# A change to a kernel

A Trainium2 kernel in raw Bass. Each change is traced through the code before it is run; then its result is given, and at the end why.

## The inputs

From the reference program:

~~~python
D_MODEL = 1024
BATCH = 1
SEQ = 1024
DEPTH = 2
DEC_BATCH = 1
DEC_SEQ = 32
PAST_LEN = 256
CHUNK = 64
N_AB_LAYERS = (DEPTH + 1) // 2
N_C_LAYERS = DEPTH // 2
A_WIDTH = D_MODEL // 2
B_WIDTH = D_MODEL // 2
B_GROUPS = 8
B_HEAD_DIM = B_WIDTH // B_GROUPS
GMLP_CHUNK = 128
CONV_A_WIDTH = 31
C_WIDTH = D_MODEL
CONV_C_WIDTH = 3
D_FF = 2816
CONV_F_WIDTH = 3
EPS = 1e-6
kernel_name = "hybrid_streaming_conv_gmlp_encoder_step"
_drawn_inputs = setup_inputs
def setup_inputs(seed: int = 0) -> dict:
    key = jax.random.key(seed)
    ks = jax.random.split(key, 24)
    nrm = jax.random.normal
    f32 = jnp.float32
    d = D_MODEL
    return {
        "x_prompt": nrm(ks[0], (BATCH, SEQ, d), f32),
        "x_sample": nrm(ks[1], (DEC_BATCH, DEC_SEQ, d), f32),
        "state_conv_a": 0.5 * nrm(ks[2], (N_AB_LAYERS, DEC_BATCH, CONV_A_WIDTH - 1, A_WIDTH), f32),
        "state_conv_c": nrm(ks[3], (N_C_LAYERS, DEC_BATCH, CONV_C_WIDTH - 1, C_WIDTH), f32),
        "state_ffn": nrm(ks[4], (DEPTH, DEC_BATCH, CONV_F_WIDTH - 1, D_FF), f32),
        "norm_mix": 1.0 + 0.05 * nrm(ks[5], (DEPTH, d), f32),
        "norm_ffn": 1.0 + 0.05 * nrm(ks[6], (DEPTH, d), f32),
        "norm_final": 1.0 + 0.05 * nrm(ks[7], (d,), f32),
        "w_in_ab": nrm(ks[8], (N_AB_LAYERS, d, 2 * A_WIDTH + 2 * B_WIDTH), f32) * d ** -0.5,
        "conv_a_w": nrm(ks[9], (N_AB_LAYERS, CONV_A_WIDTH, A_WIDTH), f32) * CONV_A_WIDTH ** -0.5,
        "conv_a_b": 0.02 * nrm(ks[10], (N_AB_LAYERS, A_WIDTH), f32),
        "ln_a_g": 1.0 + 0.05 * nrm(ks[11], (N_AB_LAYERS, A_WIDTH), f32),
        "ln_a_b": 0.02 * nrm(ks[12], (N_AB_LAYERS, A_WIDTH), f32),
        "ln_v_g": 1.0 + 0.05 * nrm(ks[13], (N_AB_LAYERS, B_WIDTH), f32),
        "ln_v_b": 0.02 * nrm(ks[14], (N_AB_LAYERS, B_WIDTH), f32),
        "ws_b": nrm(ks[15], (N_AB_LAYERS, B_GROUPS, GMLP_CHUNK, GMLP_CHUNK), f32) * GMLP_CHUNK ** -0.5,
        "bs_b": 1.0 + 0.05 * nrm(ks[16], (N_AB_LAYERS, B_GROUPS, GMLP_CHUNK), f32),
        "w_out_ab": nrm(ks[17], (N_AB_LAYERS, A_WIDTH + B_WIDTH, d), f32) * (A_WIDTH + B_WIDTH) ** -0.5,
        "w_in_c": nrm(ks[18], (N_C_LAYERS, d, 3 * C_WIDTH), f32) * d ** -0.5,
        "conv_c_w": nrm(ks[19], (N_C_LAYERS, CONV_C_WIDTH, C_WIDTH), f32) * CONV_C_WIDTH ** -0.5,
        "w_out_c": nrm(ks[20], (N_C_LAYERS, C_WIDTH, d), f32) * C_WIDTH ** -0.5,
        "w_up": nrm(ks[21], (DEPTH, d, 2 * D_FF), f32) * d ** -0.5,
        "conv_f_w": nrm(ks[22], (DEPTH, CONV_F_WIDTH, D_FF), f32) * CONV_F_WIDTH ** -0.5,
        "w_down": nrm(ks[23], (DEPTH, D_FF, d), f32) * D_FF ** -0.5,
    }
def setup_inputs(seed=0):
    import zlib
    import numpy as np
    out = dict(_drawn_inputs(seed))
    spreads = {}
    factors = {'conv_a_b': 2.819, 'ln_a_b': 5.895, 'ln_v_b': 3.01}
    for name, (base, spread) in spreads.items():
        noise = np.random.default_rng([zlib.crc32(name.encode()), seed]).standard_normal(out[name].shape)
        drawn = base * np.exp(spread * noise) if base else spread * noise
        out[name] = __import__('jax').numpy.asarray(drawn.astype(out[name].dtype))
    for name, factor in factors.items():
        out[name] = (out[name] * factor).astype(out[name].dtype)
    return out
~~~

## The kernel

This version passes the check below. Parts that the changes do not touch are left out, as marked.

~~~python
import numpy as np
import concourse.bass as bass
from concourse import mybir
from contextlib import ExitStack
F32 = mybir.dt.float32
F32R = mybir.dt.float32r
ALU = mybir.AluOpType
ACT = mybir.ActivationFunctionType
P = 128
D = 1024
SEQ = 1024
DEC = 32
DFF = 2816
AW = 512
TAPS_A = 31
EPS = 1e-6
KD = D // P
SAMPLE = SEQ
COLS = SEQ + DEC
CUTS = (0, 352, 704, COLS)
CH = CUTS[1]
# ... lines 22 to 24 left out
ROW_TILES = 9
# ... lines 26 to 28 left out
HA = TAPS_A - 1
A_COLS = HA + SEQ + HA + DEC
AO_COLS = A_COLS - HA
AO_SAMPLE = SEQ + HA
POOL_TAPS = 10
DVE_TAPS = TAPS_A - POOL_TAPS
LAST_TAPS = 17
_SIZES = [("gain", 5 * KD), ("conv_c_w", KD * 3), ("state_c", KD * 2), ("conv_f_w", 2 * FF_TILES * 3),
          ("state_f", 2 * FF_TILES * 2), ("conv_a_w", 4 * TAPS_A), ("conv_a_b", 4), ("ln_a_g", 4), ("ln_a_b", 4),
          ("ln_v_g", 4), ("ln_v_b", 4), ("state_a", 4 * HA)]
OFF = {}
_at = 0
for _name, _size in _SIZES:
    OFF[_name] = _at
    _at += _size
N_CONST = _at
AB_CONST = OFF["conv_a_w"]
AB_SLABS = 24
JOB_A = [0, 2, 4, 14]
JOB_V = [6, 7, 9, 11]
JOB_VT = [8, 10, 12, 13]
JOB_S = [16, 18, 20, 22]
JOB_DOWN_B = 24
JOB_DOWN_A = 32
AB_JOBS = 40
# ... lines 54 to 59 stand in the diff
                                                                                                (2, P)])]
FINAL_STATS = sum(len(rows) for rows in FINAL_ROWS)
POOL_Y = [(0, m) for m in (4, 5, 6, 7, 0, 1, 2, 3)] + [(1, m) for m in (4, 5, 6, 7)] + [(2, KD - 1)]
DVE_Y = [(1, m) for m in (0, 1, 2, 3)] + [(2, m) for m in range(KD - 1)]
Y_STORES = ((0, 4, 6), (0, 6, KD), (0, 0, 3), (0, 3, 4), (1, 0, 2), (1, 4, 6), (1, 2, 4), (1, 6, KD), (2, 0, 4),
            (2, 4, 7), (2, 7, KD))
SUM_BANK = 5
def final_bank(n):
    return n if n < 6 else (n - 6) % 5
def final_read_before(n):
    return n // 3 - 1 if n < 6 else n - 5 if n < 11 else n - 4
KP = KD // 2
HALF = COLS // 2
PART = HALF // 2
HALF_PROMPT = SEQ - HALF
X_B11, X_T1, X_B21, X_B22, X_T2, X_T3, X_T4 = (HALF * i for i in range(7))
X_B12 = X_T1
KP_COLS = 7 * HALF
GROUPS = 7
ENTRY = KP * P
RING = 4
ROW_REST = COLS - 8 * P
C_BLOCKS = KD // 2
BLOCKS = (None, FF_BLOCKS, C_BLOCKS, FF_BLOCKS)
GATE_DONE, A21_DONE, FIRST_DONE = 3, 5, 6
# ... lines 85 to 89 left out
    pairs, last = (3 if p == 2 else 2), BLOCKS[p] - 1
# ... lines 91 to 140 left out
def _tables():
    released, last_step = [], []
    after = []
# ... lines 144 to 150 left out
    for n, a in enumerate(after):
# ... lines 152 to 177 left out
def evacuated(job):
    return job + 1 if job < JOB_V[0] else job - 7
def first_pool_tap(c):
    return LAST_TAPS if c == 3 else DVE_TAPS
POOL_SUMS = 3
DVE_SUMS = KD - POOL_SUMS - 1
ACT0 = [0, 8, 8 + FF_TILES, 8 + FF_TILES + KD]
CONV0 = [None, 0, FF_TILES, FF_TILES + KD]
def build(nc, x_in, slabs, consts_in, mix_in, bs_in, lnv_in, y_out, a_state, c_state, f_state, v_out):
    with ExitStack() as ctx:
# ... lines 188 to 218 left out
        PLAIN = KD * COLS
# ... lines 220 to 231 left out
        bn = ab_small(tail_hi, ROW_TILES * 6)
        mv = ab_small(tail_hi, ROW_TILES * 2)
        var_eps = ab_small(tail_hi, ROW_TILES)
        rstd = ab_small(tail_hi, ROW_TILES)
        neg_mean = ab_small(tail_hi, ROW_TILES)
# ... lines 237 to 243 left out
        psum = ctx.enter_context(nc.psum_tensor("psum", [P, 8, 512], F32))
# ... lines 245 to 248 left out
        hi_t = xs_hi[:, 0:PLAIN].rearrange("p (m n) -> p m n", m=KD)
        lo_t = xs_lo[:, 0:PLAIN].rearrange("p (m n) -> p m n", m=KD)
# ... lines 251 to 256 left out
        def chunk(c):
            return slice(CUTS[c], CUTS[c + 1])
# ... lines 259 to 288 left out
        v_rows = x[:, 0:ROW_TILES * AW].rearrange("p (t f) -> p t f", t=ROW_TILES)
        at = ROW_TILES * AW
# ... lines 291 to 309 left out
        def plain_ring(n):
            at = 2 * n % RING * ENTRY
            return slice(at, at + SLAB)
# ... lines 313 to 325 left out
        SPREAD_BANKS = (6, 6, 0)
        def halves_of(bank):
            return psum[:, bank:bank + 2, 0:PART]
# ... lines 329 to 346 left out
        tile_done = sem("tile_done")
        tile_evacuated = sem("tile_evacuated")
# ... lines 349 to 351 left out
        squares_summed = sem("squares_summed")
        part_summed = sem("part_summed")
        stats_ready = sem("stats_ready")
# ... lines 355 to 365 left out
        act_ready = sem("act_ready")
# ... lines 367 to 424 left out
        def _(sp):
# ... lines 426 to 428 left out
            def load_slabs(first, end):
                for n in range(first, end):
# ... lines 431 to 453 left out
            sp.wait_ge(squares_summed, DVE_SUMS)
# ... lines 455 to 461 left out
            sp.wait_ge(tile_evacuated, evacuated(JOB_S[3]))
# ... lines 463 to 487 left out
            for c, first, end in Y_STORES:
                if (c, end - 1) in POOL_Y:
                    sp.wait_ge(y_ready_pool, POOL_Y.index((c, end - 1)) + 1)
                else:
                    sp.wait_ge(y_ready, DVE_Y.index((c, end - 1)) + 1)
                cols = final_chunk(c)
                sp.dma_start(y_out[first * P:end * P, cols].rearrange("(m p) n -> p m n", p=P),
                             x_t[:, first:end, cols]).then_inc(stored, 16)
            sp.wait_ge(stored, 16 * (3 + len(Y_STORES)))
        @block.tensor
        def _(pe):
            def split_product(out, w, hi, lo, start, stop, reopen=False):
                nc.tensor.matmul(out, w_hi[:, w], hi, start=start, stop=False, skip_group_check=reopen)
                nc.tensor.matmul(out, w_hi[:, w], lo, start=False, stop=False, skip_group_check=reopen)
                return nc.tensor.matmul(out, w_lo[:, w], hi, start=False, stop=stop, skip_group_check=reopen)
            def tile_at(slab, i):
                return slice(slab.start + i * P, slab.start + (i + 1) * P)
            def bank(pset, c):
                return psum[:, 3 * pset + c, 0:CUTS[c + 1] - CUTS[c]]
            def up_part(pset, slab, ks, job=None):
                last = None
                for k in ks:
                    for c in range(3):
                        if job is not None and k == 0 and c == 2:
                            banks_free(job)
                        cols = chunk(c)
                        last = split_product(bank(pset, c), tile_at(slab, k), hi_t[:, k, cols], lo_t[:, k, cols],
                                             k == 0, k == KD - 1)
                return last
            def banks_free(job):
                if JOB_V[0] <= job - 2 <= JOB_VT[3]:
                    pe.wait_ge(v_evacuated, job - 2 - JOB_V[0] + 1)
                elif job >= 2:
                    pe.wait_ge(tile_evacuated, evacuated(job - 2))
            def wide_banks_free(job):
                if JOB_V[0] <= job - 2 <= JOB_VT[3] and job - 2 in JOB_V:
                    pe.wait_ge(v_wide_read, JOB_V.index(job - 2) + 1)
                elif job - 2 in WIDE_READS:
                    pe.wait_ge(wide_read, WIDE_READS.index(job - 2) + 1)
                else:
                    banks_free(job)
            def slab_ready(n):
                pe.wait_ge(weights_ready, LAST_STEP[n] + 1)
                return plain_ring(n)
            def up_job(job, n, pset):
                wide_banks_free(job)
                up_part(pset, slab_ready(n), range(KD), job).then_inc(tile_done, 1)
            def down_tile(pset, slab, i, k, slot, n_k, job=None, acts=None):
                for c in range(3):
                    if job is not None and c == 2:
                        banks_free(job)
                    if acts is not None and c == 2:
                        pe.wait_ge(act_ready, acts)
                    cols = chunk(c)
                    last = split_product(bank(pset, c), tile_at(slab, i), ah[slot][:, cols], al[slot][:, cols],
                                         k == 0, k == n_k - 1)
                return last
            def rms_stats(out, tiles=range(ROW_TILES)):
                for t in tiles:
# ... lines 547 to 554 stand in the diff
                    n = P if t < 8 else ROW_REST
                    out = psum[:, 6 + t // 4, (t % 4) * P:(t % 4 + 1) * P] if t < 8 else rest
                    last = nc.tensor.transpose(out, r_col[0:n, t:t + 1].to_broadcast([n, P]), ident[0:n, 0:n])
                last.then_inc(r_spread, 1)
            def first_jobs():
                pe.wait_ge(first_half_ready, 1)
                for k in range(KD):
                    if k == 4:
                        slab_ready(0)
                    pe.wait_ge(xg_ready, k + 1)
                    last = up_part(0, plain_ring(0), [k])
                last.then_inc(tile_done, 1)
                pe.wait_ge(first_half_ready, 2)
# ... lines 568 to 578 stand in the diff
                pe.wait_ge(v_wide_read, c + 1)
                wide_banks_free(job)
                for t in range(8):
                    if t == 5:
                        pe.wait_ge(v_evacuated, JOB_V[c] - JOB_V[0] + 1)
                        banks_free(job)
                    nc.tensor.transpose(psum[:, s + t // 4, (t % 4) * P:(t % 4 + 1) * P],
                                        tmp[c % 2][:, t * P:(t + 1) * P], ident[:])
                nc.tensor.transpose(psum[0:DEC, s + 2, 0:P], tmp[c % 2][:, SAMPLE:SAMPLE + DEC],
                                    ident[:]).then_inc(tile_done, 1)
            def mix(c):
                job = JOB_S[c]
                s = 3 * (job % 2)
                banks_free(job)
                both = [(slice(64 * h, 64 * h + 64), 2 * c + h) for h in range(2)]
                for n in range(8):
                    for rows, g in both:
                        nc.tensor.matmul(psum[rows, s + n // 4, (n % 4) * P:(n % 4 + 1) * P],
                                         v_rows[:, n, 64 * g:64 * g + 64], mix_w[:, g, :],
                                         start=True, stop=True)
                for rows, g in both:
                    nc.tensor.matmul(psum[rows, s + 2, DEC:DEC + P], ones, mix_w[:, g, :],
                                     start=True, stop=True)
                for rows, g in both:
                    nc.tensor.matmul(psum[rows, s + 2, 0:DEC], v_rows[0:DEC, 8, 64 * g:64 * g + 64],
# ... lines 604 to 608 left out
            def a_rows(t):
# ... lines 610 to 613 left out
                if t >= 2:
                    pe.wait_ge(row_stats, ROW_TILES + t - 1)
# ... lines 616 to 621 left out
            def spread_ln(n, col, job):
                b0 = 3 * ((job - 1) % 2)
                pe.wait_ge(tile_evacuated, evacuated(job - 1))
                if n == 0:
                    pe.wait_ge(neg_mean_ready, 2)
                    pe.wait_ge(row_stats, 2 * ROW_TILES)
                else:
                    pe.wait_ge(ln_copied, 1)
                for t in range(ROW_TILES):
                    k = P if t < 8 else DEC
                    out = psum[:, 6 + t // 4, (t % 4) * P:(t % 4 + 1) * P] if t < 8 else \
                        psum[:, b0, CH + 2:CH + 2 + DEC]
                    last = nc.tensor.transpose(out, col[0:k, t:t + 1].to_broadcast([k, P]), ident[0:k, 0:k])
                last.then_inc(ln_spread, 1)
            def a_statistics(m, k):
                step = 4 * m + k
                if ROWS_STEP <= step < ROWS_STEP + ROW_TILES:
                    a_rows(step - ROWS_STEP)
                for n, col in enumerate((rstd, neg_mean)):
                    if step == SPREAD_STEP + n:
                        spread_ln(n, col, JOB_DOWN_B + m)
                if step == SPREAD_STEP + 3:
                    pe.wait_ge(ln_copied, 2)
            pe.wait_ge(consts_made, 4)
# ... lines 646 to 652 stand in the diff
            turn_v(0)
            up_job(9, 8, 1)
            turn_v(1)
            up_job(11, 9, 1)
            turn_v(2)
            turn_v(3)
            up_job(14, 10, 0)
            up_job(15, 11, 1)
            pe.wait_ge(v_ready, ROW_TILES)
            pe.wait_ge(mask_set, 1)
            for c in range(4):
                mix(c)
                up_job(JOB_S[c] + 1, 12 + c, 1)
            for m in range(KD):
                slab = slab_ready(16 + m // 2)
                wide_banks_free(JOB_DOWN_B + m)
                for k in range(4):
                    a_statistics(m, k)
                    if m == 0 and k < 3:
                        pe.wait_ge(act_ready, k + 1)
                    elif m == 0:
                        pe.wait_ge(b_wide_ready, 1)
                    last = down_tile(m % 2, slab, m % 2 * 4 + k, k, k, 4, None if k else JOB_DOWN_B + m,
                                     4 if (m, k) == (0, 3) else None)
# ... lines 677 to 679 left out
            for m in range(KD):
                slab = slab_ready(20 + m // 2)
                wide_banks_free(JOB_DOWN_A + m)
                for k in range(4):
                    if m == 0:
                        pe.wait_ge(act_ready, 4 + k + 1)
                    last = down_tile(m % 2, slab, m % 2 * 4 + k, k, k, 4, None if k else JOB_DOWN_A + m)
                last.then_inc(tile_done, 1)
            def block_product(slab, which, first_bank, kp, opens, closes, reopen=False):
                for h in range(2):
                    at = kp * KP_COLS + which + h * PART
                    last = split_product(psum[:, first_bank + h, 0:PART], tile_at(slab, kp), xs_hi[:, at:at + PART],
                                         xs_lo[:, at:at + PART], opens, closes, reopen=reopen)
                return last
            def group(slab, which, first_bank, opens):
                for h in range(2):
                    for kp in range(KP):
                        at = kp * KP_COLS + which + h * PART
                        last = split_product(psum[:, first_bank + h, 0:PART], tile_at(slab, kp),
# ... lines 699 to 701 left out
            def first_pair(p):
# ... lines 703 to 722 left out
                pe.wait_ge(squares_summed, DVE_SUMS * (p + 1))
                for kp in range(KP):
                    last = block_product(a21, X_B11, Z_BANK, kp, kp == 0, False)
                    if kp < KP - 1:
                        rms_stats(psum[:, 7, 0:ROW_TILES], range(3 * kp, 3 * kp + 3))
# ... lines 728 to 801 left out
            def down(p, unit):
                b = unit[1]
                for m in range(KD):
                    if m % 4 == 0:
                        pe.wait_ge(weights_ready, step_of(p, unit, m // 4) + 1)
                        slab = ring(p, unit, m // 4)
                    down_banks_free(p, unit, m)
                    for k in range(2):
                        if m == 0:
                            pe.wait_ge(act_ready, ACT0[p] + 2 * b + k + 1)
                        last = down_tile(m % 2, slab, m % 4 * 2 + k, k, k, 2)
                    last.then_inc(tile_done, 1)
            def join(p, unit):
                acts = ACT0[p] + 2 * unit[1] - 2
                for m in range(KD):
                    if m % 2 == 0:
                        pe.wait_ge(weights_ready, step_of(p, unit, m // 2) + 1)
                        slab = ring(p, unit, m // 2)
                    if m == 0:
                        for k in range(4):
                            pe.wait_ge(act_ready, acts + k + 1)
                            for i in range(2):
                                if k == 0:
                                    down_banks_free(p, unit, i)
                                last = down_tile(i, slab, 4 * i + k, k, k, 4)
                                if k == 3:
                                    last.then_inc(tile_done, 1)
                    elif m > 1:
                        down_banks_free(p, unit, m)
                        for k in range(4):
                            last = down_tile(m % 2, slab, m % 2 * 4 + k, k, k, 4)
# ... lines 833 to 845 left out
            def chunk_stats(c):
                if c == 0:
                    pe.wait_ge(squares_summed, DVE_SUMS * 5)
                else:
                    pe.wait_ge(part_summed, (KD - 1) * c)
                for t, (at, rows) in enumerate(FINAL_ROWS[c]):
# ... lines 852 to 854 left out
                last.then_inc(stats_ready, 1)
            def chunk_spread(c, bank=None):
                if bank is None:
                    bank = SPREAD_BANKS[c]
# ... lines 859 to 861 left out
                for t, (at, rows) in enumerate(FINAL_ROWS[c]):
                    at -= FINAL_CUTS[c]
                    last = nc.tensor.transpose(psum[:, bank, at:at + rows],
# ... lines 865 to 868 left out
            for c in range(3):
                cols = final_chunk(c)
                width = FINAL_CUTS[c + 1] - FINAL_CUTS[c]
                for m in range(KD):
# ... lines 873 to 880 left out
                    slab = ring(3, unit, m // 4)
                    for k in range(2):
                        if n == 0:
                            pe.wait_ge(act_ready, ACT0[3] + FF_TILES - 1 + k)
                        last = split_product(psum[:, final_bank(n), 0:width], tile_at(slab, 2 * (m % 4) + k),
# ... lines 886 to 892 left out
        def _(pool):
# ... lines 894 to 900 left out
            def split_lo(step, slab, src):
                pool.wait_ge(weights_hi, step + 1)
                nc.gpsimd.tensor_tensor(w_lo[:, slab], src, w_hi[:, slab].bitcast(F32),
                                        ALU.subtract).then_inc(weights_ready, 1)
            def split_lo_halves(step, slab, src):
                pool.wait_ge(weights_hi, step + 1)
                a, b = slice(slab.start, slab.start + ENTRY), slice(slab.start + ENTRY, slab.stop)
                nc.gpsimd.tensor_tensor(w_lo[:, a], src[:, 0:ENTRY], w_hi[:, a].bitcast(F32), ALU.subtract)
                nc.gpsimd.tensor_tensor(w_lo[:, b], src[:, ENTRY:SLAB], w_hi[:, b].bitcast(F32),
                                        ALU.subtract).then_inc(weights_ready, 1)
            def lo(n):
                split_lo(LAST_STEP[n], plain_ring(n), raw_at(n))
            def entry_lo(p, b, q, *entries):
                for i in entries:
                    split_lo(step_of(p, ("pair", b, q), i), ring(p, ("pair", b, q), i), entry(p, b, q, i))
            def early_squares(k, p, m, parts=square, cols=slice(0, COLS)):
                pool.wait_ge(square_ready, KD * p + m + 1)
                if m > 1:
                    pool.wait_ge(early_sum, POOL_SUMS * k + m - 1)
                nc.gpsimd.tensor_tensor(sumsq[:, cols], (parts[0] if m == 1 else sumsq)[:, cols],
                                        parts[m][:, cols], ALU.add).then_inc(early_sum, 1)
            def r_of_frames(p):
                pool.wait_ge(mean_sq_ready, p + 1)
                nc.gpsimd.tensor_tensor(r_col[:, 0:ROW_TILES], mean_sq[:, 0:ROW_TILES], minus_half[:, 0:ROW_TILES],
                                        ALU.pow).then_inc(r_col_ready, 1)
            def pool_taps(c, first, end):
                for i in range(first, end):
# ... lines 928 to 933 stand in the diff
                            pool.wait_ge(a_sample_done, c - 1)
                        a = tap_prod[(POOL_TAPS * c) % 2]
                    else:
                        pool.wait_ge(a_pool_sum, (POOL_TAPS - 1) * c + i - 1)
                        a = pool_sum[c % 2]
                    nc.gpsimd.tensor_tensor(pool_sum[c % 2], a, tap_prod[(POOL_TAPS * c + i) % 2],
                                            ALU.add).then_inc(a_pool_sum, 1)
            def glu_sample(c):
                pool.wait_ge(tile_evacuated, evacuated(JOB_A[c] + 1))
                pool.wait_ge(sigmoid_done, c + 1)
                nc.gpsimd.tensor_tensor(a_in[c][:, A_COLS - DEC:A_COLS], tmp[0][:, SAMPLE:SAMPLE + DEC],
                                        tmp[1][:, SAMPLE:SAMPLE + DEC], ALU.mult).then_inc(glu_sample_written, 1)
            def conv_sample(c):
                pool.wait_ge(a_acc_s, c + 1)
                pool.wait_ge(a_pool_sum, (POOL_TAPS - 1) * c + TAPS_A - first_pool_tap(c) - 1)
                nc.gpsimd.tensor_tensor(a_out[c][:, AO_SAMPLE:AO_SAMPLE + DEC], conv_s,
                                        pool_sum[c % 2][:, AO_SAMPLE:AO_SAMPLE + DEC],
                                        ALU.add).then_inc(a_sample_done, 1)
            def v_sample():
                pool.wait_ge(v_ready, ROW_TILES)
                pool.wait_ge(mix_loaded, 48)
                nc.gpsimd.tensor_tensor(lnv_g, lnv_g, v_rows[0:DEC, 8, :], ALU.mult).then_inc(v_sample_ready, 1)
                pool.wait_ge(v_sample_ready, 1)
                nc.gpsimd.tensor_tensor(lnv_g, lnv_g, lnv_b, ALU.add).then_inc(v_sample_ready, 1)
            def row_rstd(n):
                pool.wait_ge(var_ready, n)
                nc.gpsimd.tensor_tensor(rstd, var_eps, minus_half[:, 0:ROW_TILES], ALU.pow).then_inc(rstd_ready, 1)
            def last_lo(p, i):
                if p == 1:
                    if i == 1:
                        pool.wait_ge(act_ready, 8)
# ... lines 965 to 998 left out
            def first_lo(n):
                slab = plain_ring(n)
                a, b = slice(slab.start, slab.start + ENTRY), slice(slab.start + ENTRY, slab.stop)
# ... lines 1002 to 1009 left out
            pool.wait_ge(squares_summed, DVE_SUMS)
            lo(2)
            r_of_frames(0)
            for slot in range(2, 19):
# ... lines 1014 to 1018 left out
                for c, first, end in A_PLAN.get(slot, ()):
                    pool_taps(c, first, end)
# ... lines 1021 to 1025 left out
                if slot == 16 + (ROWS_STEP + ROW_TILES) // 8:
                    row_rstd(2)
            slab = plain_ring(20)
            pool.wait_ge(weights_hi, LAST_STEP[20] + 1)
            for i in range(2):
                part = slice(slab.start + i * ENTRY, slab.start + (i + 1) * ENTRY)
# ... lines 1032 to 1041 left out
            def chunk_y(first, end):
                for i in range(first, end):
# ... lines 1044 to 1058 left out
        def _(act):
            def hi(n):
# ... lines 1061 to 1063 left out
                nc.scalar.activation(w_hi[:, plain_ring(n)], raw_at(n), ACT.Copy).then_inc(weights_hi, 1)
# ... lines 1065 to 1081 left out
            def xg_high(p, m):
                nc.scalar.activation(hi_t[:, m, :], x_t[:, m, :], ACT.Identity,
                                     scale=cst("gain", p * KD + m)).then_inc(xg_hi_ready, 1)
            def tap_products(c, first, end):
                for i in range(first, end):
# ... lines 1087 to 1095 left out
                    k = first_pool_tap(c) + i
                    nc.scalar.activation(tap_prod[(POOL_TAPS * c + i) % 2], a_in[c][:, k:k + AO_COLS], ACT.Identity,
                                         scale=cst("conv_a_w", c * TAPS_A + k)).then_inc(a_tap_product, 1)
            def sample_products(c, first, end):
                if c >= 2:
                    act.wait_ge(a_acc_s, c - 1)
                for k in range(first, end):
                    src = a_in[c][:, AO_SAMPLE + k:AO_SAMPLE + k + DEC]
                    w = cst("conv_a_w", c * TAPS_A + k)
                    out = s_prod[c % 2][:, k * DEC:(k + 1) * DEC]
                    if k == 0:
                        nc.scalar.activation(out, src, ACT.Identity, scale=w,
                                             bias=cst("conv_a_b", c)).then_inc(s_product, 1)
                    else:
                        nc.scalar.activation(out, src, ACT.Identity, scale=w).then_inc(s_product, 1)
            def sigmoid_gate(c):
                act.wait_ge(tile_evacuated, evacuated(JOB_A[c] + 1))
                nc.scalar.activation(tmp[1], tmp[1], ACT.Sigmoid).then_inc(sigmoid_done, 1)
                act.wait_ge(ab_const_loaded, 16)
                act.wait_ge(squares_summed, DVE_SUMS)
# ... lines 1116 to 1128 left out
            nc.scalar.activation(var_eps, ones[:, 0:ROW_TILES], ACT.Copy).then_inc(var_eps_set, 1)
            def first_hi(n, i):
                act.wait_ge(raw_loaded[n] if i else first_half_loaded[n], 16)
                at = plain_ring(n).start + i * ENTRY
# ... lines 1133 to 1149 left out
            nc.scalar.activation(tmp[0][:, 0:CUTS[2]].rearrange("p (c n) -> p c n", c=2), psum[:, 0:2, 0:CH], ACT.Copy)
            nc.scalar.activation(tmp[0][:, chunk(2)], psum[:, 2, 0:REST], ACT.Copy).then_inc(tile_evacuated, 1)
# ... lines 1152 to 1155 left out
            nc.scalar.activation(r_rows[:, 1024:COLS], psum[:, 3, CH + 30:CH + 30 + ROW_REST],
                                 ACT.Copy).then_inc(r_ready, 1)
            def v_out_of_psum(c):
# ... lines 1159 to 1166 left out
                nc.scalar.activation(tmp[c % 2][:, 0:CUTS[2]].rearrange("p (c n) -> p c n", c=2),
                                     psum[:, b:b + 2, 0:CH], ACT.Copy).then_inc(v_wide_read, 1)
                nc.scalar.activation(tmp[c % 2][:, chunk(2)], psum[:, b + 2, 0:REST],
# ... lines 1170 to 1178 left out
            def v_norm():
                act.wait_ge(neg_mean_ready, 1)
                for t in reversed(range(ROW_TILES)):
# ... lines 1182 to 1185 left out
            def b_hi(c):
# ... lines 1187 to 1189 left out
                act.wait_ge(tile_evacuated, evacuated(JOB_S[c] + 1))
                part = chunk(2) if c == 3 else slice(0, COLS)
                nc.scalar.activation(ah[c][:, part], tmp[0][:, part], ACT.Copy).then_inc(act_hi_ready, 1)
            for slot in range(2, 19):
                if slot in (7, 8, 9, 10):
                    v_out_of_psum(slot - 7)
                if slot == 10:
                    v_rows_out_of_psum(2)
                if slot == 16:
                    b_hi(3)
                hi(slot + 1)
                if slot in (2, 4, 6):
                    sigmoid_gate(slot // 2 - 1)
                if slot in (8, 9):
                    v_rows_out_of_psum(slot - 8)
                if slot == 10:
                    v_rows_out_of_psum(3)
                if slot == 12:
                    sigmoid_gate(3)
                if slot in (13, 14, 15):
                    b_hi(slot - 13)
                for c, first, end in A_PLAN.get(slot, ()):
                    tap_products(c, first, end)
                    if first == 0:
                        last_a(c)
                    if end == (TAPS_A - first_pool_tap(c) if c < 3 else 6):
# ... lines 1216 to 1224 stand in the diff
                nc.scalar.activation(dst[:, 0:SEQ], psum[:, 6:8, :].rearrange("p a b -> p (a b)"), ACT.Copy)
                nc.scalar.activation(dst[:, AO_SAMPLE:AO_SAMPLE + DEC], psum[:, b0, CH + 2:CH + 2 + DEC],
                                     ACT.Copy).then_inc(ln_copied, 1)
            ln_out_of_psum(0, 0)
            ln_out_of_psum(1, 0)
            hi(20)
            def a_silu(c):
                act.wait_ge(a_normed, c + 1)
                nc.scalar.activation(a_out[c], a_out[c], ACT.Silu, scale=cst("ln_a_g", c),
                                     bias=cst("ln_a_b", c)).then_inc(a_silu_done, 1)
            for c in range(4):
                a_silu(c)
            for c in range(4):
                act.wait_ge(a_silu_done, c + 1)
                if c < 3:
                    act.wait_ge(act_free, c + 1)
                else:
                    act.wait_ge(tile_done, JOB_DOWN_A)
                nc.scalar.activation(ah[c][:, 0:SEQ], a_out[c][:, 0:SEQ], ACT.Copy)
                nc.scalar.activation(ah[c][:, SAMPLE:SAMPLE + DEC], a_out[c][:, AO_SAMPLE:AO_SAMPLE + DEC],
                                     ACT.Copy).then_inc(act_hi_ready, 1)
            def last_down(p, read):
                for m in range(KD):
                    if m in (0, 2, 4):
# ... lines 1249 to 1255 left out
                    if m > 5:
                        act.wait_ge(squares_summed, DVE_SUMS * p + m - 5)
# ... lines 1258 to 1279 left out
            def t_high(p, kp):
                made = 3 * (KP * (p - 1) + kp)
                for i, (at, t) in enumerate(((X_T3, t3), (X_T2, t2), (X_T4, t4))):
                    act.wait_ge(t_made, made + 1 + i)
                    nc.scalar.activation(xs(xs_hi, kp, at), t, ACT.Copy).then_inc(t_hi, 1)
            def first_pair(p):
# ... lines 1286 to 1288 left out
                act.wait_ge(squares_summed, DVE_SUMS * (p + 1))
# ... lines 1290 to 1331 left out
            def up_free(p, unit):
# ... lines 1333 to 1335 left out
                elif p != 2:
                    act.wait_ge(act_ready, ACT0[p] + 2 * (b - 1) + q + 1)
# ... lines 1338 to 1423 left out
            last_down(1, lambda m: evacuated(JOB_DOWN_A + m))
# ... lines 1425 to 1468 left out
        def _(dve):
            def wide_banks(pset):
                return psum[:, 3 * pset:3 * pset + 2, 0:CH]
            def rest_bank(pset, at=0, end=REST):
                return psum[:, 3 * pset + 2, at:end]
            def wide(ap):
                return ap[:, 0:CUTS[2]].rearrange("p (c n) -> p c n", c=2)
            def times_r(done, pset, out):
                dve.wait_ge(tile_done, done)
                dve.tensor_tensor(wide(out), wide_banks(pset), wide(r_rows), ALU.mult).then_inc(wide_read, 1)
                dve.tensor_tensor(out[:, chunk(2)], rest_bank(pset), r_rows[:, chunk(2)],
                                  ALU.mult).then_inc(tile_evacuated, 1)
            def late_squares(k, p, m, parts=square, cols=slice(0, COLS)):
                n = DVE_SUMS * k
                dve.wait_ge(square_ready, KD * p + m + 1)
                if m > 5:
                    dve.wait_ge(squares_summed, n + m - 5)
                part = parts[4][:, cols]
                dve.tensor_tensor(part, part, parts[m][:, cols], ALU.add).then_inc(squares_summed, 1)
                if m == KD - 1:
                    dve.wait_ge(squares_summed, n + 3)
                    dve.wait_ge(early_sum, POOL_SUMS * (k + 1))
                    dve.tensor_tensor(sumsq[:, cols], sumsq[:, cols], part, ALU.add).then_inc(squares_summed, 1)
            def xg_low(m):
                dve.wait_ge(xg_hi_ready, m + 1)
                dve.scalar_tensor_tensor(lo_t[:, m, :], x_t[:, m, :], cst("gain", m),
                                         hi_t[:, m, :].bitcast(F32), ALU.mult,
                                         ALU.subtract).then_inc(xg_ready, 1)
            def add_down(done, before, pset, m, loaded=None, wide_done=None):
# ... lines 1498 to 1501 left out
                first = dve.tensor_tensor(wide(x_t[:, m, :]), wide_banks(pset), wide(x_t[:, m, :]), ALU.add)
                if wide_done is not None:
                    first.then_inc(wide_done, 1)
                dve.tensor_tensor(x_t[:, m, chunk(2)], rest_bank(pset), x_t[:, m, chunk(2)],
                                  ALU.add).then_inc(tile_evacuated, 1)
            def ab_add(job, m):
                add_down(job + 1, evacuated(job - 1), job % 2, m, loaded=32,
# ... lines 1509 to 1511 left out
            def mean_square(p, sums):
                dve.wait_ge(stats_ready, p + 1)
                dve.tensor_scalar(mean_sq[:, 0:8], sums[:, 0:8], 1.0 / D, EPS, ALU.mult, ALU.add)
                dve.tensor_scalar(mean_sq[0:ROW_REST, 8:9], sums[0:ROW_REST, 8:9], 1.0 / D, EPS, ALU.mult,
                                  ALU.add).then_inc(mean_sq_ready, 1)
# ... lines 1517 to 1520 left out
                                  1.0, None, ALU.mult).then_inc(state_saved, 1)
                dve.tensor_scalar(g[:, 2 + SEQ:2 + SEQ + GAP], cst(state_name, state_at, 2), 1.0, None,
                                  ALU.mult).then_inc(history_set, 1)
                dve.wait_ge(history_set, t + 1)
                dve.tensor_scalar(out, g[:, 0:GAP_COLS], cst(w_name, w_at), None, ALU.mult).then_inc(conv_tap, 1)
            def conv_more(t, out, w_at, w_name, k):
                dve.wait_ge(conv_tap, t * 3 + k)
                dve.scalar_tensor_tensor(out, conv_in[:, k:k + GAP_COLS], cst(w_name, w_at + k), out, ALU.mult,
                                         ALU.add).then_inc(conv_tap, 1)
            def low(out, src, high):
                return dve.tensor_tensor(out, src, high.bitcast(F32), ALU.subtract)
            dve.wait_ge(gains_loaded, 16)
            dve.memset(mean_sq[:], 1.0)
            dve.memset(mv, 0.0).then_inc(pad_cleared, 1)
            for m in range(KD):
                xg_low(m)
            for m in range(1, KD):
                dve.wait_ge(square_ready, m + 1)
                if m > POOL_SUMS + 1:
                    dve.wait_ge(squares_summed, m - POOL_SUMS - 1)
                elif m > 1:
                    dve.wait_ge(early_sum, m - 1)
                dve.tensor_tensor(sumsq[:], square[0] if m == 1 else sumsq[:], square[m],
                                  ALU.add).then_inc(squares_summed if m > POOL_SUMS else early_sum, 1)
            dve.wait_ge(squares_summed, DVE_SUMS)
            for c in range(4):
                dve.memset(a_in[c][:, 0:HA], 0.0).then_inc(glu_written, 1)
            dve.wait_ge(pad_cleared, 1)
            mean_square(0, psum[:, 0, CH + 2:CH + 2 + ROW_TILES])
            def ab_times_r(job, out):
                times_r(job + 1, job % 2, out)
            def tap(c, k):
                if first_pool_tap(c) <= k < DVE_TAPS:
                    return
                if k < DVE_TAPS:
                    w = cst("conv_a_w", c * TAPS_A + k)
                    src = a_in[c][:, k:k + SEQ]
                if k == 0:
                    dve.wait_ge(glu_written, 4 + c + 1)
                    if c:
                        dve.wait_ge(a_conv_done, c)
                    b = cst("conv_a_b", c)
                    dve.tensor_scalar(conv_acc, src, w, b, ALU.mult, ALU.add).then_inc(a_tap, 1)
                elif k < DVE_TAPS:
                    dve.wait_ge(a_tap, DVE_TAPS * c + k)
                    dve.scalar_tensor_tensor(conv_acc, src, w, conv_acc, ALU.mult, ALU.add).then_inc(a_tap, 1)
                else:
                    n = first_pool_tap(c)
                    dve.wait_ge(s_product, DVE_TAPS * c + n)
                    if c:
                        dve.wait_ge(a_sample_done, c)
                    dve.tensor_reduce(conv_s, s_prod[c % 2][:, 0:n * DEC].rearrange("p (k n) -> p n k", k=n),
                                      mybir.AxisListType.X, ALU.add).then_inc(a_acc_s, 1)
                    dve.wait_ge(a_tap, DVE_TAPS * c + n)
                    dve.wait_ge(a_pool_sum, (POOL_TAPS - 1) * c + TAPS_A - n - 1)
                    part = pool_sum[c % 2]
                    dve.tensor_tensor(a_out[c][:, 0:SEQ], conv_acc, part[:, 0:SEQ], ALU.add).then_inc(a_conv_done, 1)
            def taps(first, end):
                for step in range(first, end):
                    tap(step // (DVE_TAPS + 1), step % (DVE_TAPS + 1))
# ... lines 1581 to 1597 left out
            def v_statistics():
                dve.wait_ge(v_evacuated, 8)
                dve.wait_ge(var_eps_set, 1)
                for t in range(ROW_TILES):
                    row_moment(t, t, v_rows[0:P if t < 8 else DEC, t, :])
                dve.wait_ge(row_moments, ROW_TILES)
# ... lines 1604 to 1606 left out
            def mixed(c):
# ... lines 1608 to 1621 left out
                dve.wait_ge(tile_evacuated, evacuated(JOB_S[c]))
                dve.tensor_tensor(tmp[1], tmp[1], r_rows[:], ALU.mult).then_inc(mix_times_r, 1)
            def gated_b(c):
# ... lines 1625 to 1628 left out
                dve.tensor_tensor(tmp[0][:, chunk(2)], rest_bank(job % 2), tmp[1][:, chunk(2)],
                                  ALU.mult).then_inc(tile_evacuated, 1)
            def b_low(c):
# ... lines 1632 to 1635 left out
                part = chunk(2) if c == 3 else slice(0, COLS)
                low(al[c][:, part], tmp[0][:, part], ah[c][:, part]).then_inc(act_ready, 1)
            dve.wait_ge(r_ready, 2)
            dve.wait_ge(tile_evacuated, evacuated(0))
            dve.tensor_tensor(tmp[0], tmp[0], r_rows[:], ALU.mult)
            ab_times_r(1, tmp[1])
            glu(0)
            taps(0, 4)
            dve.wait_ge(glu_sample_written, 1)
            ab_times_r(2, tmp[0])
            taps(4, 12)
            ab_times_r(3, tmp[1])
            taps(12, 13)
            glu(1)
            taps(13, 17)
            dve.wait_ge(glu_sample_written, 2)
            ab_times_r(4, tmp[0])
            taps(17, 25)
            ab_times_r(5, tmp[1])
            taps(25, 26)
            glu(2)
            dve.wait_ge(mix_loaded, 48)
            dve.memset(mix_w[64:P, :, 0:64], 0.0).then_inc(mask_set, 1)
            taps(26, 58)
            v_statistics()
            taps(58, 60)
            neg_mean_rstd(1)
            ab_times_r(14, tmp[0])
            taps(60, 65)
            ab_times_r(15, tmp[1])
# ... lines 1666 to 1678 stand in the diff
            ab_add(JOB_DOWN_B + 1, 1)
            for t in range(ROW_TILES):
                dve.wait_ge(a_rows_ready, t + 1)
                row_moment(ROW_TILES + t, t, psum[0:P if t < 8 else DEC, 6 + t % 2, :])
                m = (ROWS_STEP + t) // 4
                if (ROWS_STEP + t) % 4 == 3:
                    ab_add(JOB_DOWN_B + m, m)
            dve.wait_ge(row_moments, 2 * ROW_TILES)
            dve.tensor_scalar(var_eps, mv_t[:, :, 1], EPS, None, ALU.add).then_inc(var_ready, 1)
            neg_mean_rstd(2)
            def a_scale(c):
                dve.wait_ge(ln_copied, 1)
                dve.tensor_tensor(a_out[c], a_out[c], tap_prod[0], ALU.mult).then_inc(a_scaled, 1)
            def a_shift(c):
                dve.wait_ge(a_scaled, c + 1)
                dve.wait_ge(ln_copied, 2)
                dve.tensor_tensor(a_out[c], a_out[c], tap_prod[1], ALU.add).then_inc(a_normed, 1)
            def a_low(c):
                dve.wait_ge(act_hi_ready, 4 + c + 1)
                low(al[c][:, 0:SEQ], a_out[c][:, 0:SEQ], ah[c][:, 0:SEQ])
                low(al[c][:, SAMPLE:SAMPLE + DEC], a_out[c][:, AO_SAMPLE:AO_SAMPLE + DEC],
                    ah[c][:, SAMPLE:SAMPLE + DEC]).then_inc(act_ready, 1)
            ab_add(JOB_DOWN_B + 4, 4)
            for c in range(4):
# ... lines 1703 to 1751 left out
            def square_sum(p, m):
# ... lines 1753 to 1755 left out
                else:
                    dve.wait_ge(squares_summed, DVE_SUMS * p + m - POOL_SUMS - 1)
                dve.tensor_tensor(sumsq[:], sumsq[:], t_sq[m], ALU.add).then_inc(squares_summed, 1)
# ... lines 1759 to 1791 left out
            def hidden_lo(p, b, q):
# ... lines 1793 to 1795 left out
                if p == 2:
                    low(al[slot][:, 0:SEQ], c_conv[q][:, 0:SEQ], ah[slot][:, 0:SEQ])
                    low(al[slot][:, SAMPLE:COLS], c_conv[q][:, SAMPLE + GAP:GAP_COLS],
                        ah[slot][:, SAMPLE:COLS]).then_inc(act_ready, 1)
                else:
                    low(al[slot], prod[q], ah[slot]).then_inc(act_ready, 1)
            def first_pair(p):
                n = pair_number(p, 0, 0)
                g = conv_in
                dve.wait_ge(squares_summed, DVE_SUMS * (p + 1))
# ... lines 1806 to 1809 left out
                mean_square(p, psum[:, 7, 0:ROW_TILES])
# ... lines 1811 to 1820 left out
                for i, bank in enumerate((Z_BANK, X_BANKS[0])):
                    dve.tensor_tensor(two(half(prod[0], i)), halves_of(bank), two(half(r_rows[:], i)),
# ... lines 1823 to 2034 left out
            def chunk_mean_square(c):
                dve.wait_ge(stats_ready, 5 + c)
# ... lines 2037 to 2040 left out
            def chunk_y(c, first, end):
# ... lines 2042 to 2046 left out
                for m in range(first, end):
# ... lines 2048 to 2177 left out
~~~

## The check

Each version is built for the chip and then run in the instruction-level simulator with its race detector on. The run must end, and the outputs must be finite and agree with the reference within bounds. A version can fail by a data race, a semaphore race, a deadlock, NaN or inf, wrong values, a read of memory that it has not written, or a refusal by the build. The simulator fills memory that was never written with NaN and refuses most reads of bytes that still belong to an earlier tile.

## Change 1, to the kernel above

~~~diff
--- before.py
+++ after.py
@@ -54,6 +54,7 @@
 WIDE_READS = [1, 2, 3, 4, 5, 14, 15] + [j + 1 for j in JOB_S] + list(range(JOB_DOWN_B, AB_JOBS))
 ROWS_STEP = 9
 WARM_UP = 44
+FIRST_STATS = {(6, 2): (0, 1), (7, 0): (2, 3), (7, 1): (4, 5), (7, 2): (6, 7, 8)}
 SPREAD_STEP = 21
 FINAL_CUTS = (0, 400, 800, COLS)
 FINAL_ROWS = [[(FINAL_CUTS[c] + rows * t, rows) for t in range(n)] for c, (n, rows) in enumerate([(4, 100), (4, 100),
@@ -547,8 +548,8 @@
                     n = P if t < 8 else ROW_REST
                     last = nc.tensor.matmul(out[0:n, t:t + 1], sumsq[:, t * P:t * P + n], one[:],
                                             start=True, stop=True)
-                if t == ROW_TILES - 1:
-                    last.then_inc(stats_ready, 1)
+                    if t == ROW_TILES - 1:
+                        last.then_inc(stats_ready, 1)
             def rms_spread(p, rest):
                 pe.wait_ge(r_col_ready, p + 1)
                 for t in range(ROW_TILES):
@@ -568,11 +569,21 @@
                 up_part(1, plain_ring(1), range(0, 4))
                 slab_ready(1)
                 up_part(1, plain_ring(1), range(4, 6))
-                pe.wait_ge(tile_evacuated, evacuated(0))
-                pe.wait_ge(squares_summed, DVE_SUMS)
-                rms_stats(psum[:, 0, CH + 2:CH + 2 + ROW_TILES])
-                up_part(1, plain_ring(1), range(6, KD)).then_inc(tile_done, 1)
+                for k in range(6, KD):
+                    for c in range(3):
+                        if (k, c) == (6, 2):
+                            pe.wait_ge(tile_evacuated, evacuated(0))
+                            pe.wait_ge(squares_summed, DVE_SUMS)
+                        rms_stats(psum[:, 0, CH + 2:CH + 2 + ROW_TILES], FIRST_STATS.get((k, c), ()))
+                        last = split_product(bank(1, c), tile_at(plain_ring(1), k), hi_t[:, k, chunk(c)],
+                                             lo_t[:, k, chunk(c)], False, k == KD - 1)
+                last.then_inc(tile_done, 1)
+            def third_job():
+                wide_banks_free(2)
+                slab = slab_ready(2)
+                up_part(0, slab, range(0, 2), 2)
                 rms_spread(0, psum[:, 3, CH + 30:CH + 30 + ROW_REST])
+                up_part(0, slab, range(2, KD)).then_inc(tile_done, 1)
             def turn_v(c):
                 job = JOB_VT[c]
                 s = 3 * (job % 2)
@@ -646,7 +657,8 @@
             for _ in range(WARM_UP):
                 nc.tensor.transpose(psum[:, 7, 0:P], ident[:], ident[:])
             first_jobs()
-            for q in range(4):
+            third_job()
+            for q in range(1, 4):
                 up_job(2 + q, 2 + q, q % 2)
             up_job(6, 6, 0)
             up_job(7, 7, 1)
@@ -928,6 +940,8 @@
                     if i == 0:
                         continue
                     pool.wait_ge(a_tap_product, POOL_TAPS * c + i + 1)
+                    if (c, i) == (3, TAPS_A - LAST_TAPS - 1):
+                        pool.wait_ge(act_ready, 4)
                     if i == 1:
                         if c >= 2:
                             pool.wait_ge(a_conv_done, c - 1)
@@ -1216,9 +1230,8 @@
                         sample_products(c, 0, first_pool_tap(c))
                 if slot == 10:
                     tap_products(2, 9, 10)
+                    sample_products(2, 0, first_pool_tap(2))
                     v_norm()
-                if slot == 11:
-                    sample_products(2, 0, first_pool_tap(2))
             def ln_out_of_psum(n, b0):
                 dst = tap_prod[n]
                 act.wait_ge(ln_spread, n + 1)
@@ -1666,13 +1679,11 @@
             glu(3)
             taps(65, 66)
             dve.wait_ge(glu_sample_written, 4)
-            for c in range(4):
-                step = 66 + 5 * c
+            for c, (step, ahead, end) in enumerate(((66, 69, 70), (70, 75, 76), (76, 80, 81), (81, 85, 85))):
                 mixed(c)
-                taps(step, step + 4)
+                taps(step, ahead)
                 gated_b(c)
-                if c < 3:
-                    taps(step + 4, step + 5)
+                taps(ahead, end)
                 b_low(c)
             ab_add(JOB_DOWN_B, 0)
             taps(85, 4 * (DVE_TAPS + 1))
~~~

### Trace

**Step 1. The hunks in diff order.**
1. `FIRST_STATS` names nine statistics tiles by (k, c): 0,1 / 2,3 / 4,5 / 6,7,8.
2. `rms_stats`: the `stats_ready` increment moves inside the loop.
3. `first_jobs`: job 1's k = 6, 7 are unrolled, with statistics matmuls into bank 0 columns 354 to 362. The new `third_job` runs k = 0, 1 of job 2 in banks 0 to 2, then `rms_spread(0, ...)` (banks 6, 7, 3), then k = 2 to 7.
4. Main list: `third_job()` is called, and the loop becomes `range(1, 4)`.
5. `pool_taps`: one wait on `act_ready` 4 at (3, 13).
6. ACT slot 10: `sample_products(2, ...)` moves from slot 11 to before `v_norm()`. It touches `s_prod[0]` and `s_product`.
7. DVE: the split of steps 66 to 85 around `mixed`, `gated_b` and `b_low` changes.

**Step 2. `rms_stats` with the moved increment.** An empty tuple runs no trip, so the unbound `t` of the old placement does not arise. Over the calls, t = 0 to 8 each appear once, and `stats_ready` gets one increment at t = 8. The later caller `range(3 * kp, 3 * kp + 3)` behaves as it did. The count closes.

**Step 3. Job 1 unrolled.** At (6,0) and (6,1) `.get` gives `()`, and the products go into banks 3 and 4. At (6,2) the waits are `tile_evacuated` 1 and `squares_summed` 4, then tiles 0 and 1. At (7,2) tiles 6, 7, 8 come first, then the last product into bank 5 with `k == KD - 1` as stop. Start is False throughout, and k = 0 opened the groups in the earlier `up_part(1, ..., range(0, 4))`.

Could the statistics' `start=True` clear an open group? It clears bits only in bank 0, as the Trainium skill's PSUM page has it (bank × quadrant). Job 0 in bank 0 is finished and copied out by the ACT pair ending in `tile_evacuated`. Job 1's groups lie in banks 3 to 5, so nothing is lost.

**Step 4. Who reads the statistics.** DVE runs `mean_square(0, psum[:, 0, CH + 2:CH + 2 + ROW_TILES])`. It waits `stats_ready` 1, then two `tensor_scalar` instructions read bank 0, and the second increments `mean_sq_ready`. Pool's `r_of_frames(0)` waits for that and increments `r_col_ready`. PE's `rms_spread` begins `pe.wait_ge(r_col_ready, p + 1)`.

In the old order `rms_spread` ran before job 2, so every bank 0 write of job 2 came after the DVE reads. That wait was the ordering edge.

**Step 5. Does job 2 still have an edge?** In `third_job` the order is `wide_banks_free(2)`, `slab_ready(2)`, `up_part(0, slab, range(0, 2), 2)`, and only then `rms_spread`. By hand:
- `wide_banks_free(2)`: job − 2 = 0. It is not in the V range, and `WIDE_READS` starts at 1, so it falls to `banks_free(2)`, which waits `tile_evacuated` ≥ `evacuated(0)` = 1. PE already met that at (6,2), and it is ACT's copy of job 0, before the statistics existed.
- `slab_ready(2)`: waits `weights_ready` for slab 2. Pool's code is `pool.wait_ge(squares_summed, DVE_SUMS)`, `lo(2)`, `r_of_frames(0)`. `lo(2)` stands before the `mean_sq_ready` wait, so its increment does not imply that `mean_square` has run. `lo(2)` needs `weights_hi` from ACT. The printed `hi` passes through lines that are left out, but no printed line there waits on `mean_sq_ready`.
- The wait inside `up_part` at k = 0, c = 2 is `banks_free(2)` again, and it comes after bank 0 has been written.

First trip, k = 0, c = 0: `split_product(bank(0, 0), ...)` writes `psum[:, 0, 0:352]` with `start=True`. Nothing printed orders this after DVE's reads of `psum[:, 0, 354:363]`.

**Step 6. Is that a conflict with disjoint columns?** Job 2 covers columns 0 to 351 and the statistics 354 to 362, so no byte is shared. The PSUM page states that a TensorE write and a VectorE read in one bank × quadrant collide even on disjoint columns, and that a guard must go by bank, not address. The matmul covers all four quadrants of bank 0. The first `tensor_scalar` reads all 128 partitions of it, and the second reads partitions 0 to 31.

Could time keep them apart? Between the t = 8 increment and job 2 stand the (7,2) product of three matmuls and the wait in `slab_ready(2)`, and PE does not wait for DVE there. DVE also has `pad_cleared` and its four memsets to finish, and these depend on nothing from PE. The likely timing separates them, but no semaphore does.

The same kernel guards this shape elsewhere: `spread_ln` puts columns 354 to 385 in a bank, and `pe.wait_ge(ln_copied, 2)` at step 24 (m = 6, k = 0) stands before bank 0 is used again. The corresponding edge is missing here.

**Step 7. Deadlock through `third_job`?** PE now needs slab 2 before it spreads. Pool does `lo(2)` before `r_of_frames`, and the old chain already needed `lo(2)` to reach `r_col_ready`. ACT's `hi(2)` therefore already preceded its wait on the spread. No cycle forms. The rest bank 3 is safe from DVE, which waits `r_ready` 2 before `ab_times_r(1, ...)`.

**Step 8. Pool's wait.** For c = 3 there are 14 products, i = 0 to 13, and the wait falls on the last. `act_ready` 4 comes from `b_low(3)`. DVE needs the resulting `a_pool_sum` 40 only at step 87, in `taps(85, 88)` after `b_low(3)`. Whether Pool reaches this before a slab split that mix jobs still need depends on `A_PLAN`, which is left out. No printed line shows a cycle.

**Step 9. ACT move.** `sample_products(2)` waits `a_acc_s` 1, from step 21 on DVE, which precedes everything `v_norm` waits for. Its order after c = 0 and c = 1 is kept, so the `s_product` counts hold. The reuse of `s_prod[0]` is covered by that same wait.

**Step 10. DVE split.** The ranges 66–69, 69–70, 70–75, 75–76, 76–80, 80–81, 81–85, 85–85 cover 66 to 84 once each. Steps 83 and 84 (k = 17, 18) return at once. Only instruction order moves, and step 66 still waits `a_conv_done` 3 from step 65.

**Step 11. Weighing.** The only fault found is job 2 entering bank 0 with no order against `mean_square(0)`. It is a missing happens-before edge, so a detector working by bank should report it on every schedule. A check by bytes alone would miss it, and the values would then probably be right. The `A_PLAN` question is second and unproved. The forecast is a PSUM bank race.

Verdict before the run: it fails with a data race (chance of passing: 24 in 100).

### Result

The version failed with a data race.

~~~text
PsumBankConflict: PSUM bank conflict (core 0): DVE READ(psum) and the earlier PE WRITE(psum) both use PSUM bank 0, partitions 0-31, and nothing orders them: the earlier instruction is PE instruction #209 and engine DVE is only synchronized with PE instructions through #194.
Prior Instruction I-735 :  PE Matmult out=[dt.float32@psum_set:[[4096, 128], [1, 352]]] in=[dt.float32r@xs_hi_50_set+1056:[[14784, 128], [1, 352]], dt.float32r@w_lo_56_set+128:[[2048, 128], [1, 128]]] start_tensor_calc=False stop_tensor_calc=False tile_size=(128, 128) tile_position=(0, 0) 
Current Instruction I-21044 : DVE TensorScalarPtr wait:S[stats_ready]>=1 out=[dt.float32@mean_sq_63_set:[[10, 128], [1, 8]]] in=[dt.float32@psum_set+354:[[4096, 128], [1, 8]], 0.0009765625, 0.000001] op0=AluOpType.mult reverse0=False op1=AluOpType.add reverse1=False apply_transpose=False is_tensor_scalar_addr=False is_scalar_tensor_tensor=False is_tensor_tensor_scan=False negate_second_output=False 
~~~

## Trying a fix

Steps 5 and 6 found this fault. PE #209, I-735, reads `w_lo` at 128 and `xs_hi` at 1056: job 2, k = 1, c = 0. DVE's I-21044 reads columns 354 to 361 after `stats_ready`, hence only through PE #194. This repair orders job 2 after `mean_square(0)`.

~~~diff
--- before.py
+++ after.py
@@ -582,4 +582,5 @@
                 wide_banks_free(2)
                 slab = slab_ready(2)
+                pe.wait_ge(mean_sq_ready, 1)
                 up_part(0, slab, range(0, 2), 2)
                 rms_spread(0, psum[:, 3, CH + 30:CH + 30 + ROW_REST])
~~~

`mean_sq_ready` is incremented by the second DVE read of bank 0, so both reads precede job 2. The spread still follows k = 1. `mean_square(0)` needs nothing later from PE, so no cycle forms, and the next increment needs statistics that PE makes later. The old order got this edge through `r_col_ready`. What remains is Pool's wait on `act_ready` 4, whose place in the left-out `A_PLAN` may hide a deadlock. The edge itself looks sound, so passing is likely. Chance of passing: 84 in 100.

The patched version passed the check.

The patched version passed, which bears out the forecast that no cycle forms and that no further fault shows in the simulator; it was not run on a chip. The patch cures the fault. It gives up the overlap of job 2's first products with `mean_square(0)`, but keeps them ahead of the spread. The code shows another place: statistics in bank 6, which the printed lines leave unused until `rms_spread`.

## Why change 1 failed

The rule is the PSUM page's: a TensorE write and a VectorE read in one bank and quadrant need an order between them, even when their columns are disjoint. In the kernel before change 1, `rms_spread` stood ahead of job 2, and its wait on `r_col_ready` supplied that order.

A chip would be exposed too: the page says that overlapping accesses raise `PSUM_COLLISION` and that colliding reads mostly return wrong data. Whether they overlap on silicon was not run.

The trace in hindsight. The trace's verdict was right, and by the real cause. Step 5 decided it, and step 6 supplied the bank rule.

One statement of step 6 stays open: "The likely timing separates them". The message lists PE #209 as earlier than DVE's read. It is the twelfth matmul of job 2 and its last write to bank 0 before the wait in `rms_spread`. The message gives no times, so it neither shows nor rules out a gap.

Step 7 found no cycle, and step 8 left a doubt over deadlock that rested on the left-out `A_PLAN`. The patched version keeps the order inside `third_job`, with one wait more, and the Pool wait as it was, so for the simulator it bears out step 7 and settles step 8. Step 9 did not ask who writes the sample columns of `a_in[2]` before the moved read; the pass covers that too.

To carry over. When a matmul job is moved ahead of a step that waited for another engine's reply, check every PSUM bank and quadrant the job writes for reads and writes by other engines that only that wait had ordered. Compare by bank and quadrant, since disjoint columns do not protect.
